# A change to a kernel

A Trainium2 kernel in Tile for eight cores. Each change is traced through the code before it is run; then its result is given, and at the end why.

## The inputs

From the reference program:

~~~python
D_MODEL = 2048
BATCH = 1
SEQ = 512
DEPTH = 1
MEM_LEN = 256
HEAD_DIM = 64
A_WIDTH = 3 * D_MODEL // 8
A_HEADS = A_WIDTH // HEAD_DIM
A_PATTERNS = ((128, 1), (512, 4), (2048, 16))
B_WIDTH = D_MODEL // 4
B_HEADS = B_WIDTH // HEAD_DIM
BLOCK_Q = 128
C_HEADS = 4
C_VW = 3 * D_MODEL // 8
C_DV = C_VW // C_HEADS
C_DK = C_DV // 2
C_KW = C_HEADS * C_DK
C_GATE_RANK = 16
C_GATE_TAU = 16.0
C_CHUNK = 64
MIX_WIDTH = A_WIDTH + B_WIDTH + C_VW
PROJ_SPLITS = (A_WIDTH, A_WIDTH, A_WIDTH, B_WIDTH, B_WIDTH, B_WIDTH, B_HEADS, C_KW, C_KW, C_VW, C_VW, C_GATE_RANK)
PROJ_WIDTH = sum(PROJ_SPLITS)
CROSS_HEADS = 4
CROSS_DH = 128
CROSS_WIDTH = CROSS_HEADS * CROSS_DH
D_FF = ((8 * D_MODEL // 3 + 127) // 128) * 128
CONV_W = 3
REL_BUCKETS = 32
REL_MAX_DIST = 2048
EPS = 1e-6
kernel_name = 'hybrid_dilated_fox_gla_block'
_drawn_inputs = setup_float32
def setup_float32(seed: int = 0) -> dict:
    key = jax.random.key(0)
    ks = jax.random.split(key, 21)
    def nrm(k, shape, scale):
        return jax.random.normal(k, shape, jnp.float32) * scale
    def gain(k, shape):
        return 1.0 + 0.05 * jax.random.normal(k, shape, jnp.float32)
    return {
        'x': nrm(ks[0], (BATCH, SEQ, D_MODEL), 1.0),
        'mem': nrm(ks[1], (BATCH, MEM_LEN, D_MODEL), 1.0),
        'rel_table': nrm(ks[2], (REL_BUCKETS, A_HEADS), 0.5),
        'mem_norm': gain(ks[3], (D_MODEL,)),
        'norm_final': gain(ks[4], (D_MODEL,)),
        'norm_mix': gain(ks[5], (DEPTH, D_MODEL)),
        'w_in': nrm(ks[6], (DEPTH, D_MODEL, PROJ_WIDTH), D_MODEL ** -0.5),
        'f_bias': 3.0 + nrm(ks[7], (DEPTH, B_HEADS), 0.1),
        'c_gate_w2': nrm(ks[8], (DEPTH, C_GATE_RANK, C_KW), C_GATE_RANK ** -0.5),
        'c_gate_b': nrm(ks[9], (DEPTH, C_KW), 0.1),
        'c_norm': gain(ks[10], (DEPTH, C_DV)),
        'w_out': nrm(ks[11], (DEPTH, MIX_WIDTH, D_MODEL), MIX_WIDTH ** -0.5),
        'norm_cross': gain(ks[12], (DEPTH, D_MODEL)),
        'w_cq': nrm(ks[13], (DEPTH, D_MODEL, CROSS_WIDTH), D_MODEL ** -0.5),
        'w_ckv': nrm(ks[14], (DEPTH, D_MODEL, 2 * CROSS_WIDTH), D_MODEL ** -0.5),
        'w_co': nrm(ks[15], (DEPTH, CROSS_WIDTH, D_MODEL), CROSS_WIDTH ** -0.5),
        'norm_ffn': gain(ks[16], (DEPTH, D_MODEL)),
        'w_up': nrm(ks[17], (DEPTH, D_MODEL, 2 * D_FF), D_MODEL ** -0.5),
        'conv_w': nrm(ks[18], (DEPTH, CONV_W, D_FF), CONV_W ** -0.5),
        'conv_b': nrm(ks[19], (DEPTH, D_FF), 0.02),
        'w_down': nrm(ks[20], (DEPTH, D_FF, D_MODEL), D_FF ** -0.5),
    }
def setup_float32(seed=0):
    import zlib
    import numpy as np
    out = dict(_drawn_inputs(seed))
    spreads = {}
    factors = {'mem_norm': 7.73,
     'f_bias': 54.48,
     'c_gate_b': 3.45,
     'c_norm': 2.95,
     'norm_cross': 8.0,
     'conv_b': 36.901,
     'norm_ffn': 8.0}
    for name, (base, spread) in spreads.items():
        noise = np.random.default_rng([zlib.crc32(name.encode()), seed]).standard_normal(out[name].shape)
        drawn = base * np.exp(spread * noise) if base else spread * noise
        out[name] = __import__('jax').numpy.asarray(drawn.astype(out[name].dtype))
    for name, factor in factors.items():
        out[name] = (out[name] * factor).astype(out[name].dtype)
    return out
def setup_inputs():
    return {k: jnp.asarray(v).astype(jnp.bfloat16) for k, v in setup_float32(0).items()}
~~~

## The kernel

This version passes the check below. Parts that the changes do not touch are left out, as marked.

~~~python
import math
import numpy as np
import ml_dtypes
import concourse.bass as bass
from concourse import mybir
G = 2
S, D, KT = 512, 2048, 16
R = S // G
NB = R // 128
NCH = R // 64
RO = R // 8
EPS = 1e-6
# ... lines 13 to 16 left out
BF = mybir.dt.bfloat16
HF = mybir.dt.float16
F32 = mybir.dt.float32
# ... lines 20 to 30 left out
def _bucket(dist):
    d = np.maximum(dist, 1).astype(np.float32)
    large = 16 + (np.log(d / 16) / math.log(2048 / 16) * 16).astype(np.int32)
    return np.where(dist < 16, dist, np.minimum(large, 31)).astype(np.int32)
def _bias_tables():
    t = np.zeros((3, 34, 640), np.float32)
    t[:, 32] = NEG
    for n, top in enumerate((511, 383, 511)):
        for u in range(639):
            d = top - u
            if 0 <= d < S:
                c = int(d <= 128) + int(d % 4 == 0) + int(d % 16 == 0)
                if c:
                    t[n, _bucket(np.array([d]))[0], u] = 1.0
                    hi = np.float32(ml_dtypes.bfloat16(math.log(c)))
# ... lines 46 to 48 left out
class Plan:
    HOP = 0.12
    def __init__(self):
        self.free = {}
        self.flags = {}
        self.slots = {}
        self.ready = 0.0
        self.last = None
        self.queue = []
        self.dma = 0.0
        self.bias = 0.0
    def issue(self, engine, cost, latency=0.0):
        start = max(self.free.get(engine, 0.0), self.ready + (self.HOP if self.last != engine else 0.0))
# ... lines 62 to 69 stand in the diff
            self.dma = max(self.dma, at) + cost
            if f:
                self.flags[f] = self.dma + 2.0
            if f and f == flag:
                break
    def eta(self, flag):
        if flag in self.flags:
            return self.flags[flag]
        t = self.dma
        for at, cost, f in self.queue:
            t = max(t, at) + cost
            if f == flag:
                return t + 2.0
        return None
    def send(self, cost):
        t = self.ready + 0.8
        self.drain(t + 1.0)
        self.dma = max(self.dma, t) + cost
        return self.dma + 1.5
    def add(self, flag, at=None):
        self.flags[flag] = self.ready if at is None else at
    def spawn(self, gen):
        self.threads.append([self.ready, self.last, gen, None, 0.0])
    def run(self, *gens):
        self.threads = threads = [[0.0, None, *(g if isinstance(g, tuple) else (0.0, g))] for g in gens]
        threads[:] = [[t, e, g, None, bias] for t, e, bias, g in threads]
        while threads:
            best = key = None
            for t in threads:
                blocked, at = t[3], t[0]
                if blocked is not None:
                    if isinstance(blocked, str):
                        if not self.slots[blocked]:
                            continue
                    else:
                        etas = [self.eta(f) for f in blocked]
                        if None in etas:
                            continue
                        at = max(at, *etas)
                now = self.free.get("PE", 0.0)
                k = ((max(at, now) if t[4] > 0 else at + t[4]), t[4]) if at <= now else (at, t[4])
                if best is None or k < key:
                    best, key = t, k
            assert best is not None, [t[3] for t in threads]
            if isinstance(best[3], tuple):
                for f in best[3]:
                    if f not in self.flags:
                        self.drain(0.0, f)
                best[0] = max([best[0]] + [self.flags[f] for f in best[3]])
            self.ready, self.last, best[3] = best[0], best[1], None
            try:
                r = next(best[2])
            except StopIteration:
                threads.remove(best)
                continue
            best[0], best[1] = self.ready, self.last
            if isinstance(r, float):
                best[0] = max(best[0], r)
            elif r is not None:
                best[3] = r
class Engine:
    def __init__(self, real, name, plan):
        self._real, self._name, self._plan = real, name, plan
    def __getattr__(self, op):
# ... lines 134 to 136 left out
        def call(*a, **k):
# ... lines 138 to 143 left out
            if self._name == "PE":
                cost = max(n * 0.52e-3 * (4 if op == "matmul" and k["rhs"].dtype == F32 else 1), 0.03)
            elif self._name == "ACT":
                cost, latency = 0.1 + n * 0.84e-3, 0.12
            elif self._name == "POOL":
                cost = 0.1 + n * 1.1e-3
            else:
                src = k.get("in_", k.get("in0", a[1] if len(a) > 1 else None))
                fast = op in ("tensor_copy", "tensor_scalar") and src.space != bass.MemoryType.PSUM
                cost = 0.07 + n * (0.55e-3 if fast else 1.04e-3)
            self._plan.issue(self._name, cost, latency)
# ... lines 155 to 159 left out
def _kernel(tc, ins, outs):
    nc = tc.nc
    F = Plan()
    pool, sync = nc.gpsimd, nc.sync
    pe, dve, act = Engine(nc.tensor, "PE", F), Engine(nc.vector, "DVE", F), Engine(nc.scalar, "ACT", F)
    gp = Engine(nc.gpsimd, "POOL", F)
# ... lines 166 to 171 stand in the diff
    causal_c = nc.inline_tensor(causal.astype(bf16), name="causal_c")
    triu_c = nc.inline_tensor(np.triu(np.ones((64, 64), np.float32)), name="triu_c")
    sel_np = np.zeros((4, 64, 8), np.float32)
    for m in range(4):
        sel_np[m, :, 2 * m:2 * m + 2] = 1.0
    sel_c = nc.inline_tensor(sel_np, name="sel_c")
# ... lines 178 to 181 left out
    const_guard, cp = enter("const", "left")
    wq_guard, wqp = enter("wq", "left")
    pb_guard, pb = enter("attn", "left")
    pa_guard, p1 = enter("proj", "right")
# ... lines 186 to 188 left out
    F.slots = {t: [0.0] * n for t, n in COUNT.items()}
# ... lines 190 to 192 left out
    def slot(tag, shape, dt, name):
# ... lines 194 to 197 left out
        if t > F.ready:
            F.ready = t
# ... lines 200 to 211 left out
    def give(tag):
        F.slots[tag].append(F.ready)
    def wait(*flags):
        if not all(f in F.flags for f in flags):
            yield flags
        F.ready = max([F.ready] + [F.flags[f] for f in flags])
    def until(t):
        if t > F.ready:
            yield float(t)
# ... lines 221 to 225 left out
    def enter_exchange(stream, outs, sems):
        aps = [t[:] for t in outs]
        with tc.collective(replica_groups=GROUPS, shared_outs=aps, sems=sems, stream=stream) as cc:
            cc.wait_entry_barrier(synchronizes=aps)
        return [cc, list(cc.sems)]
    ALL, EACH = dict(repeat="R p f -> S p R f"), dict(rearrange="R p S f -> S p R f")
    def send(block, cost, *parts):
        cc, slots = block
# ... lines 234 to 238 left out
        return F.send(cost)
    def gather(block, dst, src):
        return send(block, size(dst[:]) * 2 / 0.36e6, (dst, src[:], ALL))
# ... lines 242 to 245 left out
    def copy(e, out, in_, scale=None):
        if e is act:
            act.activation(out, in_, ACTF.Copy, scale=1.0 if scale is None else scale)
        elif scale is None:
            dve.tensor_copy(out, in_)
        else:
            dve.tensor_scalar(out=out, in0=in_, scalar1=scale, scalar2=None, op0=ALU.mult)
    wT = [p1.tile([128, KT, 128], BF, name=f"wT{i}") for i in range(3)]
    wT.append(p1.tile([128, KT, 112], BF, name="wT3"))
    wT.append(p1.tile([128, KT, 97], BF, name="wT4"))
    wRc = p1.tile([128, KT, 192], BF, name="wRc")
    O_QA, O_KA, O_VA, O_QB, O_KB, O_VB, O_F = 0, 768, 1536, 2304, 2816, 3328, 3840
    O_CQ, O_CK, O_CV, O_CR, O_GL = 3848, 4232, 4616, 5384, 6152
    ident = cp.tile([128, 128], HF, name="ident")
    identb = p1.tile([128, 128], BF, name="identb")
    grows = cp.tile([32, 128], BF, name="grows")
    gcols = cp.tile([128, 4, KT], BF, name="gcols")
    gains = {n: gcols[:, i, :] for i, n in enumerate(("norm_mix", "mem_norm", "norm_cross", "norm_ffn"))}
    side_t = wqp.tile([128, 2, D], BF, tag="w_co0", bufs=1, name="side")
# ... lines 265 to 267 left out
    pid = sync.partition_id()
    apid = act.partition_id()
    pair = pid // 2
    for b in range(4):
        e, i = ((sync, pid), (act, apid))[b % 2]
        e.dma_start(out=xo[16 * b:16 * b + 16, :], in_=ins["x"][0, bass.ds(i * 16 + b * 128, 16), :])
    sync.dma_start(out=side[64:96, :], in_=ins["mem"][0, bass.ds(pid * 32, 32), :])
    act.dma_start(out=identb[:], in_=identb_c[:, :])
    act.dma_start(out=gains["norm_mix"], in_=ins["norm_mix"][0].rearrange("(p k) -> p k", k=KT))
    act.preload_act_table_set(TABLE)
    act.dma_start(out=gains["mem_norm"], in_=ins["mem_norm"].rearrange("(p k) -> p k", k=KT))
    for i, n in enumerate(("norm_cross", "norm_ffn")):
# ... lines 280 to 293 stand in the diff
    col(wT[3], 96, 16, slice(O_GL, O_GL + 16), "w3")
    col(wT[4], 0, 96, bass.ds(pair * 96 + O_CK, 96))
    qA = pb.tile([64, S], HF, name="qA")
    kA = pb.tile([128, S], HF, name="kA")
    qH = pb.tile([128, G, R // 2], HF, name="qH")
# ... lines 299 to 301 left out
    Cc = [pb.tile([97, R + 1], F32, name=f"Cc{g}") for g in range(G)]
    states = pb.tile([96, G * NCH + 1, 96], F32, name="states")
    eAB = [pb.tile([128, 8, R], HF, name=f"eAB{g}") for g in range(G)]
    eC = [pb.tile([96, 8, R], HF, name=f"eC{g}") for g in range(G)]
# ... lines 306 to 312 stand in the diff
    a2a = [cp.tile([128, 8, 2 * RO], HF, name=f"a2a{g}") for g in range(G)]
    a_outs = [t[:] for t in (*xg, xm, kvT, *ssaC, *eC, *eAB, *eH, *a2a)]
    a_block = tc.collective(replica_groups=GROUPS, shared_outs=a_outs, sems=32, stream="a")
    acc = a_block.__enter__()
    xa = [acc, list(acc.sems)]
# ... lines 318 to 320 left out
    rel = cp.tile([34, 2], BF, name="rel")
    dve.memset(rel[:], 1.0)
    oh = [pb.tile([34, 640], BF, tag=t, bufs=1, name="oh") for t in ("sg", "osb")]
    fb_b = cp.tile([128, 1], BF, name="fb_b")
    cw2 = cp.tile([16, 96], BF, name="cw2")
    cgb_b = cp.tile([96, 1], BF, name="cgb_b")
    cn_bc = cp.tile([64, 96], BF, name="cn_bc")
    cmask = pb.tile([128, 512], BF, name="cmask")
    triu = cp.tile([64, 64], F32, name="triu")
    sel = cp.tile([64, 8], F32, name="sel")
    with nc.allow_non_contiguous_dma(reason="small vectors"):
        pool.dma_start(out=rel[0:32, 0:1], in_=ins["rel_table"][:, bass.ds(ppid, 1)])
        pool.dma_start(out=rel[0:32, 1:2], in_=ins["rel_table"][:, bass.ds(ppair + 8, 1)])
        pool.dma_start(out=oh[0][:], in_=onehot_c[0, :, :])
        pool.dma_start(out=oh[1][:], in_=onehot_c[bass.ds(phalf + 1, 1), :, :].rearrange("a p r -> (a p) r"))
        pool.dma_start(out=ident[:], in_=ident_c[:, :])
        pool.dma_start(out=cw2[:], in_=ins["c_gate_w2"][0, :, bass.ds(ppair * 96, 96)])
        pool.dma_start(out=cgb_b[:], in_=ins["c_gate_b"][0, bass.ds(ppair * 96, 96)].unsqueeze(1))
        pool.dma_start(out=fb_b[:], in_=ins["f_bias"][0:1, bass.ds(ppid, 1)].to_broadcast([128, 1]))
        pool.dma_start(out=triu[:], in_=triu_c[:, :])
        pool.dma_start(out=cmask[:], in_=causal_c[:, :])
        pool.dma_start(out=cn_bc[:], in_=ins["c_norm"][0:1, bass.ds(phalf * 96, 96)].to_broadcast([64, 96]))
        pool.dma_start(out=sel[:], in_=sel_c[bass.ds(ppair, 1), :, :].rearrange("a p r -> (a p) r"))
    acc.wait_entry_barrier(synchronizes=a_outs)
    a_block.__exit__(None, None, None)
    onesb = cp.tile([128, 128], BF, name="onesb")
    dve.memset(onesb[:], 1.0)
    eps_t = cp.tile([128, 1], F32, name="eps_t")
    dve.memset(eps_t[:], EPS)
    onesf = cp.tile([128, 128], F32, name="onesf")
    dve.memset(onesf[:], 1.0)
    fb = cp.tile([128, 1], F32, name="fb")
    cgb = cp.tile([96, 1], F32, name="cgb")
    toe = [pb.tile([128, 512], F32, name=f"toe{h}") for h in range(2)]
    pidv = dve.partition_id()
    halfv = pidv % 2
    halfa = apid % 2
    w_cq = wqp.tile([128, KT, 512], BF, name="w_cq")
# ... lines 359 to 366 stand in the diff
        col(wRc, 96, 96, bass.ds(pid * 96 + O_CR, 96), "wc", after)
        col(wT[2], 0, 64, bass.ds(pid * 64 + O_QB, 64))
        col(wT[2], 64, 64, bass.ds(pid * 64 + O_KB, 64), "w2")
        for t, o in ((0, O_QA), (1, O_KA)):
            col(wT[t], 0, 64, bass.ds(pid * 64 + o, 64))
            col(wT[t], 64, 64, bass.ds(pair * 64 + (o + 512), 64), f"w{t}")
        yield from wait("toe_out")
        wRa = W["a"] = p1.tile([128, KT, 192], BF, tag="wRa", bufs=1, name="wRa")
        col(wRa, 0, 64, bass.ds(pid * 64 + O_VA, 64))
        col(wRa, 64, 64, bass.ds(pair * 64 + (O_VA + 512), 64))
        col(wRa, 128, 64, bass.ds(pid * 64 + O_VB, 64), "wa")
        bulk_load(wck, ins["w_ckv"][0].rearrange("(p k) c -> p k c", k=KT), 1.56, "wck")
        wout = ins["w_out"][0]
        bulk_load(woH[:], wout[512:768, :].rearrange("(r p) c -> p r c", p=64), 0.4)
        t = pb.tile([128, 2, 8, 256], BF, name="wo")
        bulk_load(t[0:64, 0], wout[0:512, :].rearrange("(r p) c -> p r c", p=64), 0.8)
        bulk_load(t[64:128, 0], wout[768:1280, :].rearrange("(r p) c -> p r c", p=64), 0.8)
        bulk_load(t[0:96, 1], wout[1280:2048, :].rearrange("(r p) c -> p r c", p=96), 1.2, "wo")
        wo["AB"], wo["C"] = t[:, 0], t[0:96, 1]
        yield from wait("sss0")
        for k in range(0, KT, 4):
            if k == CQ:
# ... lines 389 to 394 stand in the diff
            sync.dma_start(out=cws[20 + i:21 + i, 64:112], in_=src[bass.ds(pid * FC + 640, 48)].unsqueeze(0))
    def inv_sqrt(out, ss, n):
        act.activation(out, ss, ACTF.Ln, bias=eps_t[0:out.shape[0], :], scale=1.0 / n)
# ... lines 398 to 400 left out
    xv = [t[:].rearrange("p r (k b f) -> p k b r f", b=NB, f=16) for t in xg]
    def blocks(g):
        yield from wait(f"x{g}")
        for k in range(0, KT, 4):
            for b in range(NB):
                o = xc[g][:, k:k + 4, b, :].rearrange("p k (r f) -> p k r f", f=16)
# ... lines 407 to 412 stand in the diff
        junk2 = pb.tile([96, D // 2], BF, tag="sbuf_s", bufs=3, name="junk2")
        ss = pb.tile([96, 4], F32, name="ss")
        act.activation(junk[:], side[:, 0:D // 2], ACTF.Square, accum_out=ss[:, 0:1])
        dve.tensor_tensor_reduce(out=junk2[:], in0=side[:, D // 2:D], in1=side[:, D // 2:D], scale=1.0, scalar=0.0,
                                 op0=ALU.mult, op1=ALU.add, accum_out=ss[:, 1:2])
# ... lines 418 to 420 left out
        dve.tensor_scalar(out=dg[:, 0, :], in0=identb[0:96, 0:96], scalar1=ss[:, 3:4], scalar2=None, op0=ALU.mult)
        dve.scalar_tensor_tensor(out=dg[:, 1, :], in0=identb[0:96, 0:96], scalar=ss[:, 3:4], in1=dg[:, 0, :],
                                 op0=ALU.mult, op1=ALU.subtract)
        ps = []
        for hk in range(2):
# ... lines 426 to 429 left out
            ps.append(p)
        def out(n, halves, gain):
            t = pb.tile([128, KT, 32], HF, tag="pT", bufs=3, name="xn0")
            w = KT // len(halves)
            dst = (*xg, xm)[n]
            for i, p in enumerate(halves):
                k = slice(i * w, i * w + w)
                dve.tensor_tensor(out=t[:, k, :], in0=p, in1=gains[gain][:, k].unsqueeze(2).to_broadcast([128, w, 32]), op=ALU.mult)
                part = slice(i * w * 32, (i + 1) * w * 32)
                F.add(f"x{n}" if i + 1 == len(halves) else f"x{n}a",
                      send(xa, 2.9 / len(halves), (dst[:, :, part], t[:, k, :].rearrange("p k f -> p (k f)"), ALL)))
# ... lines 441 to 446 stand in the diff
        yield from own_rows()
        gt = yield from glp([128, 32], BF, name="gp")
# ... lines 449 to 455 left out
                pe.matmul(p[:, k, :], lhsT=sidek[:, k, :], rhs=dg[:, h, 64:96], start=(h == 0), stop=(h == 1))
        yield
# ... lines 458 to 464 stand in the diff
            for c0 in (0, 320):
                ps = yield from glp([1, 320], name="vecp")
                pe.matmul(ps[:], lhsT=rel[:, h:h + 1], rhs=oh[h][:, c0:c0 + 320], start=True, stop=True)
                dve.tensor_copy(vec[:, c0:c0 + 320], ps[:])
                give("gla")
            v = vec
            src = bass.AP(tensor=v.tensor, offset=v.offset + 127, ap=[list(v.ap[0]), [-1, 128], [1, 512]])
            pool.dma_start(out=toe[h][:], in_=src)
            yield
        F.add("toe", F.ready + 6.0)
        F.add("toe_out", 0.0)
# ... lines 476 to 487 left out
    def rproj(b, w, n):
        yield from wait(f"xc{b // NB}")
        yield from wait(f"w{w}")
        ps = yield from big([128, n], name="rp")
        for k in range(KT):
            pe.matmul(ps[:], lhsT=xc[b // NB][:, k, b % NB, :], rhs=W[w][:, k, :], start=(k == 0), stop=(k == KT - 1))
# ... lines 494 to 496 left out
    def proj_cq(g):
        st = sts[g]
        ps = yield from tproj(g, 3, 112)
        def evacuate():
# ... lines 501 to 507 left out
            F.add(f"gate{g}")
        F.spawn(evacuate())
    def proj_ck(g):
# ... lines 511 to 520 left out
    def proj_rc(b):
        g, j = divmod(b, NB)
# ... lines 523 to 534 left out
    def proj_ra(b):
# ... lines 536 to 563 left out
    def gates(g):
        st = sts[g]
        yield from wait(f"gate{g}", f"ck{g}", *([f"f{g - 1}"] if g else []))
        gate = yield from glp([96, R], name="gate")
# ... lines 568 to 591 left out
    def gla(g):
# ... lines 593 to 618 left out
        at = yield from glp([64, NCH, 64], name="atp")
# ... lines 620 to 634 left out
        yield from wait(*[f"rc{g * NB + j}" for j in range(NB)])
# ... lines 636 to 645 left out
        gp.tensor_tensor(out=sg[:], in0=sg[:], in1=r, op=ALU.mult)
        gp.tensor_tensor(out=sg[:], in0=sg[:], in1=cn_bc[:].unsqueeze(1).to_broadcast([64, NCH, 96]), op=ALU.mult)
# ... lines 648 to 674 left out
        sent = gather(xa, ssa, ss)
        F.add(f"sss{g}")
        gp.tensor_tensor(out=osb[:], in0=osb[:], in1=sg[:], op=ALU.mult)
# ... lines 678 to 695 left out
    def soft_attn(q, k, nk, bias, vcol, dst, last, flag, pT):
# ... lines 697 to 710 left out
        dve.tensor_scalar(out=p[:, 0:nk], in0=p[:, 0:nk], scalar1=sm[:, 1:2], scalar2=None, op0=ALU.mult)
# ... lines 712 to 721 left out
        def values():
# ... lines 723 to 729 left out
            F.add(flag)
# ... lines 731 to 733 left out
    def probs(g, n):
# ... lines 735 to 738 left out
        if not pts:
            pts.append(p1.tile([128, 5, 4, 128], HF, tag="xc0", bufs=1, name="pTs"))
# ... lines 741 to 745 left out
    def attn_b(g, j):
        b = g * NB + j
        yield from wait(f"p2{g}", f"f{g}")
        mix_tiles(g)
        nk = 128 * (b + 1)
        yield from soft_attn(qB[:, b * 128:(b + 1) * 128], kB[:, 0:nk], nk,
                             cmask[:, 384 - 128 * b:384 - 128 * b + nk], 128, mAB[g][64:128, j * 128:(j + 1) * 128], b,
                             f"ab{g}{j}", lambda: probs(g, j))
    def attn_a(g, j):
        b = g * NB + j
        yield from wait(f"p0{g}", f"p1{g}", "toe")
        mix_tiles(g)
        nk = 128 * (b + 1)
        yield from soft_attn(qA[:, b * 128:(b + 1) * 128], kA[0:64, 0:nk], nk,
                             toe[0][:, 384 - 128 * b:384 - 128 * b + nk], 0, mAB[g][0:64, j * 128:(j + 1) * 128], b,
                             f"aa{g}{j}", lambda: probs(g, 2 + j))
    def attn_h(g):
        yield from wait(f"p0{g}", f"p1{g}", "toe")
        mix_tiles(g)
        nk = 256 * (g + 1)
        yield from soft_attn(qH[64:128, g, :], kA[64:128, 0:nk], nk,
                             toe[1][:, 256 - 256 * g:256 - 256 * g + nk], 64, mH[g][:], g * NB + 1,
                             f"ah{g}", lambda: probs(g, 4))
    def chain(*gens):
# ... lines 770 to 776 stand in the diff
        F.add(f"ms{g}")
    Vm = cp.tile([128, 2, 4, 128], HF, name="Vm")
    def memory_kv():
        yield from wait("x2", "wck")
        ps = yield from big([128, 256], name="kvps")
        for k in range(KT):
            pe.matmul(ps[:], lhsT=wck[:, k, :], rhs=xmv[:, k], start=(k == 0), stop=(k == KT - 1))
            if k % 4 == 3:
                yield
        F.add("kvmm")
        def evacuate():
            yield
            kvs = cp.tile([128, 256], HF, name="kvs")
            copy(pick(), kvs[:], ps[:])
            give("big")
            yield from wait("ms0", "msC0")
            F.add("kv", gather(xa, kvT, kvs))
        F.spawn(evacuate())
    xoT = cp.tile([128, KT, 64], BF, name="xoT")
    def own_rows():
        ps = yield from att([128, KT, 64], BF, name="xop")
# ... lines 798 to 813 left out
    xres = [cp.tile([128, KT, RO], F32, name=f"xres{g}") for g in range(G)]
    q4 = cp.tile([128, 4, 160], HF, name="q4")
    dve.memset(q4[:], 0.0)
    ops = {}
    def out_proj(g, part):
# ... lines 819 to 835 left out
        def evacuate():
            src = pb.tile([128, 8, 2 * RO], HF, tag="a2asrc", bufs=2, name="a2asrc")
            copy(pick(), src[:].rearrange("p s (a q) -> p a s q", q=16),
                 ps[:].rearrange("p t (b s q) -> p (t b) s q", b=NB, q=16))
# ... lines 840 to 862 left out
    def gained(g, gain, tag, bufs=1):
# ... lines 864 to 866 left out
    def cross(g):
# ... lines 868 to 886 left out
        dve.scalar_tensor_tensor(out=q4[:, :, 0:RO], in0=qp[:], scalar=128.0 ** -0.5,
                                 in1=rb.unsqueeze(1).to_broadcast([128, 4, RO]), op0=ALU.mult, op1=ALU.mult)
# ... lines 889 to 895 left out
        st = cp.tile([128, 4], F32, tag="crst", bufs=1, name="crst")
        dve.tensor_reduce(out=st[:, 0:1], in_=sp[:], op=ALU.max, axis=AX.X, negate=True)
        yield
        p = cp.tile([128, 256], HF, tag="crp", bufs=1, name="crp")
# ... lines 900 to 903 left out
        dve.tensor_scalar(out=p[:], in0=p[:], scalar1=st[:, 2:3], scalar2=None, op0=ALU.mult)
# ... lines 905 to 909 left out
        pT = cp.tile([128, 2, 128], HF, tag="crpT", bufs=1, name="crpT")
# ... lines 911 to 913 left out
        op = yield from att([128, 4, RO], name="crop")
        for h in range(4):
            for mb in range(2):
                pe.matmul(op[:, h, :], lhsT=Vm[:, mb, h, :], rhs=pT[:, mb, h * RO:(h + 1) * RO], start=(mb == 0), stop=(mb == 1))
        yield
        oT = cp.tile([128, 4, RO], HF, tag="croT", bufs=1, name="croT")
# ... lines 920 to 923 left out
        dp_ = yield from att([128, KT, RO], name="codp")
        for c in range(KT):
            for h in range(4):
                pe.matmul(dp_[:, c, :], lhsT=w_co[h // 2][:, h % 2, c * 128:(c + 1) * 128], rhs=oT[:, h, :], start=(h == 0), stop=(h == 3))
# ... lines 928 to 934 left out
        xg = gained(g, "norm_ffn", "xn")
# ... lines 936 to 938 left out
        try:
            next(rb_gen)
        except StopIteration as e:
# ... lines 942 to 948 stand in the diff
            dve.tensor_tensor(out=t[:, k], in0=xg[:, k], in1=rb.unsqueeze(1).to_broadcast([128, w, RO]), op=ALU.mult)
            F.add((f"x2{g}a", f"x2{g}")[i], send(xb[0], 1.45, (ex[g][:, :, i * w * RO:(i + 1) * w * RO],
                                                             t[:, k].rearrange("p k f -> p (k f)"), ALL)))
        give("cross")
    def split_residual(g):
# ... lines 954 to 963 stand in the diff
        n = 5 * i + t if t < 5 else 20 + i
        return cw[:, n:n + 1]
    def taps():
        yield from wait("wcq")
        ps = yield from glp([128, 24], BF, name="cwp")
        pe.transpose(ps[:], cws[:], identb[:24, :24])
        yield
        dve.tensor_copy(cw[:], ps[:])
        give("gla")
        F.add("taps")
    def consts():
        yield from wait("sx1")
        pool.memset(qB[64:97, :], 0.0)
        pool.memset(kB[64:97, :], 0.0)
        pool.memset(qB[64:65, :], -1.0)
        pool.memset(qB[96:97, :], -1.0)
        pool.memset(Cc[0][:, 0:1], 0.0)
        pool.memset(states[:, 0, :], 0.0)
        dve.tensor_copy(fb[:], fb_b[:])
# ... lines 983 to 989 stand in the diff
                yield from proj_a(g, step)
            else:
                proj, b = step
                yield from (proj(g) if b is None else proj(g * NB + b))
        F.add(f"g{g}")
    def out(g, part):
        yield from wait(*((f"mix{g}", f"opc{g}") if part else (f"mixC{g}", "wo", *([f"op{g - 1}"] if g else []))))
        yield from out_proj(g, part)
# ... lines 998 to 1008 stand in the diff
        pe.matmul(warm[:], lhsT=onesb[:], rhs=onesb[:], start=True, stop=True)
    guards = {}
    def load_co():
        nonlocal w_co
        yield from wait("kvmm", "ms0", "msC0")
        w_co = [wqp.tile([128, 2, D], BF, tag=f"w_co{h}", bufs=1, name=f"w_co{h}") for h in range(2)]
# ... lines 1015 to 1052 stand in the diff
        halo = fp.tile([128, 6, 2], F32, name="halo")
        dve.memset(halo[:], 0.0)
        nf_bc = fp.tile([128, 256], BF, name="nf_bc")
        pool.dma_start(out=nf_bc[:], in_=ins["norm_final"][bass.ds(ppid * 256, 256)].unsqueeze(0).to_broadcast([128, 256]))
# ... lines 1057 to 1065 stand in the diff
            if k == KT // 2:
                yield from wait(f"x2{g}")
            pe.matmul(ps, lhsT=w[:, k, :], rhs=x[:, k], start=(k == 0), stop=(k == KT - 1))
            if k % 4 == 3:
                yield
    def ffn_up(g, tiles):
        x = ex[g][:].rearrange("p r (k b f) -> p k b r f", b=NB, f=16)
        for t in tiles:
            yield from wait(f"wu{t // 2}" if t < 5 else "wum")
            if t < 5:
                ps = yield from big([128, 2, R], name="up")
                c = slice(t % 2 * 128, t % 2 * 128 + 128)
                yield from up_mm(g, ps[:, 0, :], wG[t // 2][:, :, c], x)
                yield from up_mm(g, ps[:, 1, :], wV[t // 2][:, :, c], x)
                gate, val = ps[:, 0, :], ps[:, 1, :]
            else:
# ... lines 1082 to 1094 stand in the diff
            dve.tensor_copy(gs[lo:hi, 0:2], halo[lo:hi, t, :])
            act.copy(gs[lo:hi, 2:R + 2], gate)
            yield
            c1 = fp.tile([128, R], F32, tag="c1", bufs=2, name="c1")
            dve.tensor_scalar(out=c1[lo:hi, :], in0=gs[lo:hi, 0:R], scalar1=tap(0, t)[lo:hi],
                              scalar2=tap(3, t)[lo:hi], op0=ALU.mult, op1=ALU.add)
            dve.scalar_tensor_tensor(out=c1[lo:hi, :], in0=gs[lo:hi, 1:R + 1], scalar=tap(1, t)[lo:hi], in1=c1[lo:hi, :],
                                     op0=ALU.mult, op1=ALU.add)
            dve.scalar_tensor_tensor(out=c1[lo:hi, :], in0=gs[lo:hi, 2:R + 2], scalar=tap(2, t)[lo:hi], in1=c1[lo:hi, :],
                                     op0=ALU.mult, op1=ALU.add)
            dve.tensor_copy(halo[lo:hi, t, :], gs[lo:hi, R:R + 2])
            yield
            sl = fp.tile([128, R], F32, tag="sl", bufs=2, name="sl")
            dve.tensor_scalar(out=sl[lo:hi, :], in0=c1[lo:hi, :], scalar1=-40.0, scalar2=None, op0=ALU.max)
            act.activation(sl[lo:hi, :], sl[lo:hi, :], ACTF.Exp, scale=-1.0)
            act.activation(sl[lo:hi, :], sl[lo:hi, :], ACTF.Ln, bias=1.0)
            act.activation(sl[lo:hi, :], sl[lo:hi, :], ACTF.Exp, scale=-1.0)
# ... lines 1112 to 1123 stand in the diff
        yield from until(sent)
        ps = yield from glp([128, NB, 256], HF, name="slabp")
        dv = d[:].rearrange("p r (t b q) -> p t b r q", t=2, b=NB)
        dc = fp.tile([128, 2, NB, 8, 16], HF, tag="slabc", bufs=1, name="slabc")
# ... lines 1128 to 1130 left out
        for t in range(2):
            for b in range(NB):
                pe.transpose(ps[:, b, t * 128:(t + 1) * 128], dc[:, t, b].rearrange("p r q -> p (r q)"), ident[:])
        yield
        s = fp.tile([128, NB, 256], F32, name=f"slab{g}")
# ... lines 1136 to 1138 left out
        F.add(f"slab{g}")
    def ffn_down(g):
        for _ in range(NB):
# ... lines 1142 to 1156 stand in the diff
        F.add(f"down{g}")
    def tail(g, j, ps):
        z = fp.tile([128, 256], F32, tag="fz", bufs=2, name="fz")
        yf = fp.tile([128, 129], F32, tag="y", bufs=2, name="y")
        y = yf[:, 0:128].bitcast(BF)
        junk = fp.tile([128, 256], F32, tag="fjunk", bufs=2, name="fjunk")
# ... lines 1163 to 1165 left out
        dve.tensor_tensor(out=y, in0=z[:], in1=nf_bc[:], op=ALU.mult)
        yield
        ye = yes[g][j]
        yield from until(send(xcx[0], 1.5, (ye, yf[:], ALL)))
        tot = fp.tile([128, 2], F32, tag="ftot", bufs=2, name="ftot")
# ... lines 1171 to 1175 left out
        o = ye[:, :, 0:128].bitcast(BF)
        for r in range(0, 8, 4):
            dve.tensor_scalar(out=o[:, r:r + 3, :], in0=o[:, r:r + 3, :], scalar1=tot[:, 1:2], scalar2=None, op0=ALU.mult)
# ... lines 1179 to 1181 left out
    def run_tails(j):
        for g in range(G):
            yield from wait(f"down{g}{j}")
            yield from tail(g, j, dps[g][j])
    dps = [[], []]
    def residuals():
        yield from wait("x20", "dn")
# ... lines 1189 to 1195 stand in the diff
        gd.__exit__(None, None, None)
~~~

## The check

Each version is built for the chip and then run in the instruction-level simulator with its race detector on. The run must end, and the outputs must be finite and agree with the reference within bounds. A version can fail by a data race, a semaphore race, a deadlock, NaN or inf, wrong values, a read of memory that it has not written, or a refusal by the build. The simulator fills memory that was never written with NaN and refuses most reads of bytes that still belong to an earlier tile. Tile gives a tile its slot at its first write; tiles of one tag take their slots in the order in which the code first writes them, while other ready work may be reordered; a deadlock over slots is found when the kernel is built.

## Change 1, to the kernel above

~~~diff
--- before.py
+++ after.py
@@ -62,8 +62,8 @@
         self.free[engine] = start + cost
         self.ready = start + cost + latency
         self.last = engine
-    def load(self, cost, flag=None):
-        self.queue.append((self.ready, cost, flag))
+    def load(self, cost, flag=None, at=None):
+        self.queue.append((self.ready if at is None else at, cost, flag))
     def drain(self, until, flag=None):
         while self.queue and (flag or max(self.dma, self.queue[0][0]) <= until):
             at, cost, f = self.queue.pop(0)
@@ -166,6 +166,7 @@
     bf16 = ml_dtypes.bfloat16
     onehot_c = nc.inline_tensor(_bias_tables(), name="onehot_c")
     eye = np.eye(128, dtype=np.float32)
+    odd_c = nc.inline_tensor(np.repeat(np.eye(2, dtype=np.float32)[:, None], 48, 1), name="odd_c")
     ident_c = nc.inline_tensor(eye.astype(np.float16), name="ident_c")
     identb_c = nc.inline_tensor(eye.astype(bf16), name="identb_c")
     causal = np.where(np.arange(512)[None, :] <= np.arange(128)[:, None] + 384, 0.0, NEG).astype(np.float32)
@@ -280,14 +281,14 @@
         act.dma_start(out=grows[i * KT:(i + 1) * KT, :], in_=ins[n][0].rearrange("(k p) -> k p", p=128))
     F.dma = 4.4
     bulk = []
-    def bulk_load(out, in_, cost=1.56, flag=None, after=None):
+    def bulk_load(out, in_, cost=1.56, flag=None, after=None, at=None):
         i = sync.dma_start(out=out, in_=in_)
         depth = 3 if len(bulk) < 20 else 2
         for dep in ([bulk[-depth]] if len(bulk) >= depth else []) + ([after] if after is not None else []):
             tc.add_manual_dep(i.ins, dep.ins.name, mybir.DependencyInfo(
                 mybir.DependencyClass.Sync, mybir.DependencyReason.DATA), reason="bulk loads")
         bulk.append(i)
-        F.load(cost, flag)
+        F.load(cost, flag, at)
     def col(t, lo, n, src, flag=None, after=None):
         bulk_load(t[:, :, lo:lo + n], w_in[:, :, src], max(0.9, n * 1.46 / 64), flag, after)
     col(wT[3], 0, 96, bass.ds(pair * 96 + O_CQ, 96))
@@ -306,7 +307,7 @@
     eH = [pb.tile([64, 8, R // 2], HF, name=f"eH{g}") for g in range(G)]
     woH = pb.tile([64, 4, 256], BF, name="woH")
     ssaC = [pb.tile([64, 8, NCH], F32, name=f"ssaC{g}") for g in range(G)]
-    xg = [p1.tile([128, 8, KT * RO], HF, name=f"xg{g}") for g in range(G)]
+    xg = [wqp.tile([128, 8, KT * RO], HF, name=f"xg{g}") for g in range(G)]
     xc = [p1.tile([128, KT, NB, 128], HF, tag=f"xc{g}", bufs=1, name=f"xc{g}") for g in range(G)]
     xm = wqp.tile([128, 8, KT * 32], HF, tag="w_co1", bufs=1, name="xm")
     kvT = cp.tile([128, 8, 256], HF, name="kvT")
@@ -359,8 +360,8 @@
     wo, W = {}, {"c": wRc}
     CQ = 8
     def loads():
-        yield from wait("x1")
-        after = xa[0].last_trigger
+        yield from wait("sx1")
+        after = triggers[0]
         with nc.allow_non_contiguous_dma(reason="one gate column"):
             col(wT[4], 96, 1, bass.ds(pid + O_F, 1), "w4", after)
         col(wRc, 0, 96, bass.ds(pid * 96 + O_CV, 96), None, after)
@@ -389,6 +390,7 @@
                 yield from wait("ms0", "msC0")
             bulk_load(w_cq[:, k:k + 4, :], ins["w_cq"][0].rearrange("(k p) c -> p k c", p=128)[:, k:k + 4, :],
                       1.56, "wcq" if k == 12 else None)
+        sync.dma_start(out=odd[:], in_=odd_c[bass.ds(pid % 2, 1), :, :].rearrange("a p r -> (a p) r"))
         for i in range(4):
             src = ins["conv_w"][0, i] if i < 3 else ins["conv_b"][0]
             sync.dma_start(out=cws[5 * i:5 * i + 5, :], in_=src[bass.ds(pid * FC, 640)].rearrange("(t p) -> t p", p=128))
@@ -407,6 +409,7 @@
                 gp.tensor_copy(o, xv[g][:, k:k + 4, b])
             yield
         F.add(f"xc{g}")
+    triggers = []
     def prep():
         yield from until(6.4)
         junk = pb.tile([96, D // 2], BF, tag="sbuf_s", bufs=3, name="junk")
@@ -441,6 +444,7 @@
         for n in range(2):
             out(n, [p[:, :, n * 32:n * 32 + 32] for p in ps], "norm_mix")
             F.add(f"sx{n}")
+            triggers.append(xa[0].last_trigger)
             yield
         give("att")
         give("att")
@@ -458,7 +462,7 @@
         out(2, [p[:]], "mem_norm")
         give("att")
     def toeplitz():
-        yield from wait("x0")
+        yield from wait("gate1")
         vecs = p1.tile([1, 2, 640], F32, tag="wRa", bufs=1, name="vec")
         for h in range(2):
             vec = vecs[:, h, :]
@@ -770,7 +774,7 @@
         for g in gens:
             yield from g
     def attention(g):
-        return [chain(attn_h(g), attn_b(g, 1)), attn_a(g, 0), chain(attn_b(g, 0), attn_a(g, 1))]
+        return [chain(attn_b(g, 1), attn_b(g, 0), attn_h(g)), attn_a(g, 0), attn_a(g, 1)]
     def send_mix(g):
         yield from wait(f"ab{g}0", f"ab{g}1", f"aa{g}0", f"aa{g}1", f"ah{g}")
         F.add(f"mix{g}", send(xa, 1.9, (eAB[g], mAB[g][:], ALL), (eH[g], mH[g][:], ALL)))
@@ -942,7 +946,7 @@
             rb = e.value
         yield
         t = cp.tile([128, KT, RO], HF, tag="x2T", bufs=2, name="x2T")
-        yield from wait("fu")
+        yield from wait("exb")
         w = KT // 2
         for i in range(2):
             k = slice(i * w, i * w + w)
@@ -954,10 +958,11 @@
         h = fp.tile([128, 8, 2 * RO], HF, tag="x2src", bufs=2, name="x2src")
         act.copy(h[:].rearrange("p r (t f) -> p (r t) f", t=2), xres[g][:])
         return x2s[g], exchange(xcx[0], x2s[g], h)
-    ex = {}
+    ex = xg
     xb, xcx, xd, x2s = [None], [None], [None], []
     fpool = [None]
     cws = cp.tile([24, 128], BF, name="cws")
+    odd = cp.tile([48, 2], F32, name="odd")
     cw = cp.tile([128, 24], F32, name="cw")
     dve.memset(cws[:], 0.0)
     def tap(i, t):
@@ -983,7 +988,7 @@
         dve.tensor_copy(cgb[:], cgb_b[:])
         yield
     ORDER = (((proj_cq, None), (proj_ck, None), (proj_rc, 0), (proj_rc, 1), 2, 0, 1, (proj_ra, 0), (proj_ra, 1)),
-             ((proj_cq, None), (proj_ck, None), (proj_rc, 0), (proj_rc, 1), 2, 0, 1, (proj_ra, 0), (proj_ra, 1)))
+             ((proj_cq, None), (proj_ck, None), 2, 0, 1, (proj_rc, 0), (proj_rc, 1), (proj_ra, 0), (proj_ra, 1)))
     def project(g):
         for step in ORDER[g]:
             if step in (0, 1, 2):
@@ -998,11 +1003,11 @@
         F.add(f"op{g}" if part else f"opc{g}")
     def ffn():
         yield from wait("x20a")
-        yield from ffn_up(0, range(6))
+        yield from ffn_up(0, TILES[0])
         yield from wait("x21a")
-        yield from ffn_up(1, range(1))
+        yield from ffn_up(1, TILES[1][:1])
         yield from ffn_down(0)
-        yield from ffn_up(1, range(1, 6))
+        yield from ffn_up(1, TILES[1][1:])
         yield from ffn_down(1)
     warm = plain("big", [128, 128], F32, "warm")
     for _ in range(24):
@@ -1015,38 +1020,47 @@
         for k in range(4):
             bulk_load(w_co[k // 2][:, k % 2, :], ins["w_co"][0].rearrange("(k p) c -> p k c", p=128)[:, k, :],
                       1.56, "wco" if k == 3 else None)
+    def open_ffn():
+        yield from wait("g0", "g1", "xc0", "xc1")
+        xb[0] = enter_exchange("b", ex, 4)
+        F.add("exb")
     def switch_up():
         nonlocal wV, wG, wM
         yield from wait("g0", "g1", "kvmm", "taps", "ab10", "ab11", "aa10", "aa11", "ah1")
         pa_guard.__exit__(None, None, None)
         guards['fu'], fu = enter("ffu", "right", reuse_waits="tile")
-        for g in range(G):
-            ex[g] = fu.tile([128, 8, KT * RO], HF, name=f"ex{g}")
-        xb[0] = enter_exchange("b", [ex[0], ex[1]], 4)
         COLS = ((0, 256), (256, 256), (512, 128))
-        wG, wV = [], []
-        for c, n in COLS:
-            wG.append(fu.tile([128, KT, n], BF, name=f"wG{c}"))
-            wV.append(fu.tile([128, KT, n], BF, name=f"wV{c}"))
-        wM = fu.tile([128, KT, 112], BF, name="wM")
+        wG, wV = [None] * 3, [None] * 3
+        wM = None
+        order = []
+        for w, c in ((wG, 0), (wV, 0), (wG, 2), (wV, 1), (None, 0), (wG, 1), (wV, 2)):
+            order.append(c)
+            if w is None:
+                wM = fu.tile([128, KT, 112], BF, name="wM")
+            else:
+                w[c] = fu.tile([128, KT, COLS[c][1]], BF, name=f"w{len(order)}")
         w_up = ins["w_up"][0].rearrange("(k p) c -> p k c", p=128)
         dve.memset(wM[:, :, 48:64], 0.0)
         for i, (c, n) in enumerate(COLS):
             for w, o in ((wG, FF), (wV, 0)):
                 for k in range(0, KT, 8):
                     bulk_load(w[i][:, k:k + 8, :], w_up[:, k:k + 8, bass.ds(pid * FC + (o + c), n)], 1.56,
-                              f"wu{i}" if w is wV and k else None)
+                              f"wu{i}" if w is wV and k else None, at=F.flags["p11"] + 3.0 if i == 0 else None)
         bulk_load(wM[:, :, 0:48], w_up[:, :, bass.ds(pid * FC + 640, 48)], 1.1)
         bulk_load(wM[:, :, 64:112], w_up[:, :, bass.ds(pid * FC + (FF + 640), 48)], 1.1, "wum")
         F.add("fu")
     def switch_down():
-        nonlocal fp, wD, wDm, halo, nf_bc, ea
+        nonlocal fp, wD, wDm, amm, ep, halo, nf_bc, ea
         yield from wait("op0", "op1", "a2a0", "a2a1", "Vm", "wo")
         pb_guard.__exit__(None, None, None)
         guards['dn'], fp = enter("dn", "left", reuse_waits="tile")
         wD = fp.tile([128, 8, 5, 256], BF, name="wD")
-        wDm = fp.tile([48, 8, 256], BF, name="wDm")
-        ea = [fp.tile([128 if t < 5 else 48, 8, R], BF, name=f"ea{t}") for t in range(6)]
+        wDm = fp.tile([112, 4, 256], BF, name="wDm")
+        dve.memset(wDm[32:64], 0.0)
+        amm = fp.tile([112, R], BF, name="amm")
+        dve.memset(amm[32:64], 0.0)
+        ep = fp.tile([112, 4, R], BF, name="ep")
+        ea = [fp.tile([128 if t < 5 else 112, 8, R], BF, name=f"ea{t}") for t in range(6)]
         x2s.extend(fp.tile([128, 8, 2 * RO], HF, name=f"x2slab{g}") for g in range(G))
         yes.extend([fp.tile([128, 8, 129], F32, name=f"ye{g}{j}") for j in range(NB)] for g in range(G))
         xcx[0] = enter_exchange("c", [*ea, *x2s, *yes[0], *yes[1]], 12)
@@ -1057,9 +1071,10 @@
         wdn = ins["w_down"][0].rearrange("(r q) c -> r q c", q=FC)
         for r in range(8):
             bulk_load(wD[:, r, :, :], wdn[r, 0:640, :].rearrange("(t p) c -> p t c", p=128), 1.0)
-        bulk_load(wDm[:], wdn[:, 640:688, :].rearrange("r p c -> p r c"), 0.6, "wd")
+        for a in range(2):
+            bulk_load(wDm[64 * a:64 * a + 48], wdn[a:8:2, 640:688, :].rearrange("r p c -> p r c"), 0.4, "wd" if a else None)
         F.add("dn")
-    wV = wG = wM = w_co = fp = wD = wDm = halo = nf_bc = ea = None
+    wV = wG = wM = w_co = fp = wD = wDm = amm = ep = halo = nf_bc = ea = None
     yes = []
     def up_mm(g, ps, w, x):
         for k in range(KT):
@@ -1082,13 +1097,15 @@
                 ps = yield from big([112, R], name="upm")
                 yield from up_mm(g, ps[:], wM[:], x)
                 gate, val = ps[64:112, :], ps[0:48, :]
-            post[6 * g + t] = (g, t, gate, val)
+            post[g, t] = gate, val
             F.add(f"up{g}{t}")
+    TILES = ((0, 1, 2, 3, 4, 5), (0, 1, 2, 3, 5, 4))
     post = {}
     def ffn_act(half):
         for n in range(half, 12, 2):
-            yield from wait(f"up{n // 6}{n % 6}", "dn")
-            g, t, gate, val = post[n]
+            g, t = n // 6, TILES[n // 6][n % 6]
+            yield from wait(f"up{g}{t}", "dn")
+            gate, val = post[g, t]
             m, lo = (128, 0) if t < 5 else (48, 64)
             hi = lo + m
             gs = fp.tile([128, R + 2], F32, tag="gs", bufs=2, name="gs")
@@ -1112,12 +1129,23 @@
             yield
             sv = fp.tile([128, R], F32, tag="sv", bufs=2, name="sv")
             dve.tensor_tensor(out=sv[0:m, :], in0=c1[lo:hi, :], in1=sl[lo:hi, :], op=ALU.mult)
-            am = fp.tile([m, R], BF, tag=f"am{m}", bufs=2, name="am")
-            dve.tensor_tensor(out=am[:], in0=val, in1=sv[0:m, :], op=ALU.mult)
+            if t < 5:
+                am = fp.tile([128, R], BF, tag="am", bufs=2, name="am")
+                dve.tensor_tensor(out=am[:], in0=val, in1=sv[0:m, :], op=ALU.mult)
+            else:
+                am = amm
+                for a in range(2):
+                    dve.scalar_tensor_tensor(out=am[64 * a:64 * a + 48, :], in0=val, scalar=odd[0:48, a:a + 1], in1=sv[0:m, :],
+                                             op0=ALU.mult, op1=ALU.mult)
             give("big")
             if g:
                 yield from wait("down0")
-            F.add(f"ea{g}{t}", gather((xcx, xd)[g][0], ea[t], am))
+            sent = gather((xcx, xd)[g][0], ea[t], am)
+            if t == 5:
+                yield from until(sent)
+                pairs = ea[5][:].rearrange("p (m a) f -> p m a f", a=2)
+                gp.tensor_tensor(out=ep[:], in0=pairs[:, :, 0], in1=pairs[:, :, 1], op=ALU.add)
+            F.add(f"ea{g}{t}", None if t == 5 else sent)
     slab = {}
     def residual(g):
         d, sent = split_residual(g)
@@ -1142,15 +1170,17 @@
             t = yield from att([128, 256], name="down")
             dps[g].append(t)
         yield from wait("wd")
-        for t, j in [(t, j) for t in range(3) for j in range(NB)] + [(t, j) for j in range(NB) for t in range(3, 6)]:
+        order = TILES
+        T = order[g]
+        for t, j in [(t, j) for t in T[:3] for j in range(NB)] + [(t, j) for j in range(NB) for t in T[3:]]:
             yield from wait(f"ea{g}{t}")
-            for r in range(8):
-                pe.matmul(dps[g][j][:], lhsT=ea[t][:, r, j * 128:(j + 1) * 128],
+            for r in range(8 if t < 5 else 4):
+                pe.matmul(dps[g][j][:], lhsT=(ea[t] if t < 5 else ep)[:, r, j * 128:(j + 1) * 128],
                           rhs=wD[:, r, t, :] if t < 5 else wDm[:, r, :],
-                          start=(t == 0 and r == 0), stop=(t == 5 and r == 7))
+                          start=(t == 0 and r == 0), stop=(t == order[g][-1] and r == 7 - 4 * (t == 5)))
                 if r % 4 == 3:
                     yield
-            if t == 5:
+            if t == order[g][-1]:
                 F.add(f"down{g}{j}")
         if g == 0:
             xd[0] = enter_exchange("d", ea, 6)
@@ -1189,7 +1219,7 @@
         yield from residual(0)
         yield from wait("x21")
         yield from residual(1)
-    F.run(prep(), consts(), taps(), load_co(), loads(), toeplitz(), blocks(0), blocks(1), project(0), (4.0, project(1)), (2.0, memory_kv()),
+    F.run(prep(), consts(), taps(), load_co(), open_ffn(), loads(), toeplitz(), blocks(0), blocks(1), project(0), (4.0, project(1)), (2.0, memory_kv()),
           out(0, 0), out(0, 1), (5.0, out(1, 0)), out(1, 1), (6.0, ffn()), *attention(0), gla(0), send_mix(0), values_mem(), switch_up(), (-20.0, cross(0)), *attention(1), gla(1), gates(0), gates(1),
           send_mix(1), cross(1), switch_down(), ffn_act(0), ffn_act(1), residuals(), run_tails(0), run_tails(1))
     for gd in (guards["dn"], guards["fu"], psum_guard, wq_guard, const_guard):
~~~

### Trace

**Step 1. Hunks, in order.**
- `load`: takes an `at`, used only by the cost model.
- `odd_c`: a DRAM constant, shape (2, 48, 2).
- `bulk_load`: passes `at` through.
- `xg`: moves from `p1` to `wqp`.
- `loads`: waits on `sx1` and depends on `triggers[0]`; adds a DMA to `odd`.
- `prep`: fills `triggers`.
- `toeplitz`: waits on `gate1` instead of `x0`.
- `attention`: reorders the chains.
- `cross`: waits on `exb` instead of `fu`.
- `ex = xg`: exchange "b" now lands in the `xg` tiles.
- `ORDER[1]`: the `proj_rc` steps follow steps 2, 0, 1.
- `ffn`, `TILES`, `post`: group 1 runs tiles 0, 1, 2, 3, 5, 4.
- `open_ffn` is new; `switch_up` loses `ex` and reorders its weight tiles.
- `switch_down`, `ffn_act`, `ffn_down`: the 48-row tile becomes a 112-row paired tile (`amm`, `ep`, `wDm`).

**Step 2. `triggers`.** `loads` wakes on `sx1`. In `prep`, n=0 adds `sx0` and appends. At n=1, `F.add("sx1")` is followed by an append with no yield between. When `loads` runs, the list has two entries, so index 0 exists and is the trigger of the first x send. It is only an added dependency of weight loads on an earlier instruction. Closed.

**Step 3. `F.flags["p11"]`.** Could it be a KeyError? `switch_up` waits for `aa10`, and `attn_a(1, 0)` first waits for `p11`. `run` resumes a waiter only after its flags are in `F.flags`. The key exists. The value feeds only the DMA time model; the data dependency stays with Tile.

**Step 4. Reuse of `xg` as `ex`.** Shapes are both [128, 8, 512] fp16, 8 KiB each. The old contents are read through `xv`, in `blocks` and in `tproj`. `open_ffn` waits for `g0` and `g1`, set after the last projection is emitted, and for `xc0` and `xc1`, set after the last copy is emitted, so those reads precede `enter_exchange("b", ex, 4)` in the code, and `wait_entry_barrier(synchronizes=aps)` covers those tiles. Can a peer write x2 data before this core has copied its x? The peer sends after the barrier, and this core enters it behind its copies. Each copy follows arrival of the stream "a" data, so no late x write remains. The four sends `x20a`, `x20`, `x21a`, `x21` match 4 semaphores. In `cross`, the local `xg = gained(...)` shadows the outer name, but `ex` still names the outer list.

**Step 5. Barrier moved earlier.** Could peers wait on each other? All cores emit the same order, and the entry needs the xc copies and the projections, which depend on the x exchange already sent and on this core's own weight loads. No later send is needed for it. `cross` waits on `exb`, set after `xb[0]` is filled. `ffn` can now pass `x20a` before `fu`, but `ffn_up` waits for `wu0` before touching `wG`, and that flag is queued only after the tiles are made. Closed.

**Step 6. Space.** Phase one moves 16 KiB from the right to the left, total unchanged. Later `fu` loses 16 KiB and `wqp` keeps it, again equal. In `fp`, `wDm` goes from 4 KiB to 2, `ep` adds 2 KiB, `amm` 512 bytes, and the two `am48` buffers (1 KiB) go. `odd` is 8 bytes before padding. No growth of note.

**Step 7. `switch_up` tiles.** The loop fills `wG[0]`, `wV[0]`, `wG[2]`, `wV[1]`, `wM`, `wG[1]`, `wV[2]`; all six entries are set, names w1 to w4, w6, w7 are distinct, and widths come from `COLS[c][1]`. The loads index by `i` and match.

**Step 8. The paired tile.** `odd_c[i, p, :]` is row i of the identity, so `odd[p, a]` is 1 where a = pid % 2. An even sender puts data in `amm[0:48]` and zeros in 64:112; an odd one does the reverse. Rows 48:64 come from `dve.memset(amm[32:64], 0.0)`, and rows 32:48 are rewritten. So all 112 rows sent are written. `ep[:, m]` adds senders 2m and 2m+1: rows 0:48 hold sender 2m, rows 64:112 sender 2m+1. One addend is always zero, so bf16 loses nothing.
`wDm[64a:64a+48, m]` loads `wdn[a:8:2]`, giving r = a + 2m, which matches. Its rows 48:64 are zero from the memset, whose overlap with the DMA on 32:48 Tile orders. The contraction over 112 rows is finite and right.

**Step 9. Operand rules.** The `scalar_tensor_tensor` has `val` in PSUM at partition 0, `sv` and `odd` in SBUF at 0, and its output at 0 or 64. The Trainium skill's Vector page allows at most one PSUM tensor input and asks that two SBUF inputs share a start quadrant; both hold. The GpSimd add reads and writes SBUF only. `odd` is written by a `sync` DMA that `loads` emits before `w_up` is queued; Tile orders the read.

**Step 10. Single-buffer reuse.** `amm` and `ep` have one copy. Group 0's tile 5 is n=5; group 1's is n=10, in the other generator. Could n=10 be emitted first? `up15` follows `ffn_down(0)`, which waits for `ea05`. So the order is fixed, and the group 1 gather also waits for `down0`. The gather's read of `amm` and PE's reads of `ep` precede their rewrite in the code.

**Step 11. `ffn_down` flags.** Group 0 order ends with 5: stop at r == 3, loop of 4. Group 1 ends with 4: stop at r == 7. Start is at t=0, r=0, first in both orders. `down{g}{j}` is added after the last t. "big" slots are taken and given in the same new order.

**Step 12. Later `toeplitz`.** `oh` uses tags `sg` and `osb` with one buffer, which `gla` takes too. Could `gla(0)` write `sg` before `toeplitz` reads `oh`? `gla` waits for `rc0` and `rc1`, which need `wRc`, loaded only after `sx1`. `gate1` needs `x1` and `w3`, queued at the start, and `project(1)` begins with `proj_cq`. So `gate1` should come first, though nothing printed fixes it. `project(0)` waiting for `wa` does not stop `project(1)` reaching `gate1`, so no cycle shows.

**Step 13. `ORDER[1]`.** With p21 earlier, `attn_b(1, 1)` may reach `probs` while `project(0)` still waits for `wa`. `probs` makes `pTs` under tag `xc0`, which `proj_ra` still reads. Whether a wait for `g0` guards this lies in the lines left out of `probs`, so it stays open as a risk. `gla(1)` still waits for its `rc` flags.

**Step 14. Weighing.** No printed line gives a certain fault. The riskiest new access is the peers' write into `xg` through exchange "b", closed by `yield from wait("g0", "g1", "xc0", "xc1")` and the entry barrier. What remains are the slot orders of steps 12 and 13, where a miss would appear as a deadlock at build. The forecast is a pass.

Verdict before the run: it passes the check (chance of passing: 71 in 100).

### Result

The version passed the check.

## Why change 1 passed

A near version deadlocked:

~~~text
concourse.bass_interp.DeadlockException: Deadlock detected!
Tile wu0_1370 (needed by I-1379, InstDMACopy from kernel.py::285) is waiting for a slot of tag 'wu0' (without tag= or offset=, a tile's tag is its name) of pool 'ffu' (bufs=1); all of that tag's slots are held by wu0_1369.
If the tiles on a line above must be live at the same time, raise bufs= for their tag or give some of them another tag.
Core 0, ins I-1380, InstDMACopy from kernel.py::285 deadlocked waiting for instruction I-1379, InstDMACopy from kernel.py::285 to start in instruction I-1380
[cut]
~~~

From that version to this one:

~~~diff
--- before.py
+++ after.py
@@ -1033,9 +1033,11 @@
         wG, wV = [None] * 3, [None] * 3
         wM = None
+        order = []
         for w, c in ((wG, 0), (wV, 0), (wG, 2), (wV, 1), (None, 0), (wG, 1), (wV, 2)):
+            order.append(c)
             if w is None:
                 wM = fu.tile([128, KT, 112], BF, name="wM")
             else:
-                w[c] = fu.tile([128, KT, COLS[c][1]], BF, name=f"wu{c}")
+                w[c] = fu.tile([128, KT, COLS[c][1]], BF, name=f"w{len(order)}")
         w_up = ins["w_up"][0].rearrange("(k p) c -> p k c", p=128)
         dve.memset(wM[:, :, 48:64], 0.0)
~~~

The place where the near version broke is the naming of the six weight tiles in `switch_up`. The deciding rule is printed in the message: without `tag=` or `offset=`, a tile's tag is its name. Here the pool has `bufs=1`, so two live tiles of one name compete for one slot.

The near version used `name=f"wu{c}"`. The loop entries `(wG, 0)` and `(wV, 0)` both became `wu0`; columns 1 and 2 pair up the same way. The message names the result: `wu0_1370` waits for a slot held by `wu0_1369`. From the creation order, the holder is likely `wG[0]` and the waiter `wV[0]`. The slot could not come free: `ffn_up` reads `wG[0]` for tile 0, then `wV[0]`, then `wG[0]` again for tile 1, so the holder's release lies behind matmuls that need the waiter's load.

In this version `order.append(c)` runs before each tile, and `name=f"w{len(order)}"` gives `w1`, `w2`, `w3`, `w4`, `w6`, `w7`; `wM` takes place five. Six names make six tags, each with its own slot. The kernel before the change was protected by `wG{c}` and `wV{c}`, with c of 0, 256 and 512. Tile found the near version's deadlock at build, so no program reached a chip.

The trace in hindsight. Step 7 decided it: "names w1 to w4, w6, w7 are distinct" holds on recount, though it does not say that an untagged tile's name is its tag, which is why distinctness matters. Step 14 ranked the peers' write into `xg` as riskiest, while the near version broke at the tile names.

For step 9, the limit of one PSUM tensor input stands on the Trainium skill's PSUM page, and the shared start quadrant is on its Vector page; the check itself holds. Step 2 is loose: for n=0, `out` sends two halves (`x0a`, then `x0`) before the append, so `triggers[0]` is the trigger left after the second half, not that of the first send; index 0 exists all the same. The semaphore count of 4, n=5 and n=10, the stops at r of 3 and 7, and the byte sums recount.

Steps 12 and 13 rested on left-out lines: the `sg` and `osb` allocations in `gla`, the waits inside `tproj`, and the omitted part of `probs`. The pass settles their slot-order doubts for this build; the chip was not run.

To carry over. When a change computes the names of untagged tiles in a loop over two lists, write out every name: in a pool with `bufs=1`, two untagged tiles of one name, with no `bufs=` of their own, that must be live together deadlock at build.
